# A change to a kernel

A Trainium2 kernel in raw Bass. Each change is traced through the code before it is run; then its result is given, and at the end why.

## The inputs

From the reference program:

~~~python
D_MODEL = 1024
BATCH = 1
SEQ = 256
DEPTH = 1
HEAD_DIM = 64
W_BR = D_MODEL // 2
N_BRANCH = 3
H_A = W_BR // HEAD_DIM
MOBA_BLOCK = 256
MOBA_TOPK = 3
MOBA_QCHUNK = 32
DIL_PAIRS = ((128, 1), (512, 4), (2048, 16))
N_DIL = len(DIL_PAIRS)
H_B = W_BR // HEAD_DIM
DIL_QCHUNK = 64
H_C = W_BR // HEAD_DIM
KV_C = 2
SWA_WINDOW = 128
N_BUCKETS = 32
REL_MAX_DIST = 2048
H_TOT = H_A + N_DIL * H_B + H_C
OFF_A = 0
OFF_B = H_A
OFF_C = H_A + N_DIL * H_B
EPS = 1e-6
NEG_INF = -1e30
SPLIT_SIZES = ([W_BR] * 4
               + [N_DIL * W_BR] * 3 + [W_BR]
               + [W_BR, KV_C * HEAD_DIM, KV_C * HEAD_DIM, W_BR]
               + [N_BRANCH * D_MODEL])
C_IN = int(sum(SPLIT_SIZES))
SPLIT_POINTS = [int(v) for v in np.cumsum(SPLIT_SIZES)[:-1]]
D_MIX = D_MODEL
ATTN_HEADS = (D_MIX // 2) // HEAD_DIM
ATTN_DIM = ATTN_HEADS * HEAD_DIM
CONV_DIM = D_MIX - ATTN_DIM
CONV_K = 3
IDX_HEADS = 8
IDX_DIM = 64
IDX_SCALE = (IDX_DIM ** -0.5) * (IDX_HEADS ** -0.5)
def setup_inputs(seed=0):
    out = dict(first_inputs(seed))
    for name, value in second_inputs(seed + 1).items():
        if name != "x":
            out[name + "_2"] = value
    return out
def setup_inputs(seed=0):
    import zlib
    import numpy as np
    out = dict(_drawn_inputs(seed))
    spreads = {}
    factors = {'ln_g': 3.984,
     'qk_g': 5.259,
     'sinks': 56.136,
     'norm1_g_2': 8.825,
     'q_norm_g_2': 64.0,
     'k_norm_g_2': 64.0,
     'kidx_norm_g_2': 48.888,
     'norm2_g_2': 8.0,
     'w_router_2': 3.931,
     'router_bias_2': 8.0,
     'w1_2': 3.971,
     'w3_2': 3.718,
     'w2_2': 3.7,
     'ws1_2': 3.541,
     'ws3_2': 3.36,
     'ws2_2': 3.353}
    for name, (base, spread) in spreads.items():
        noise = np.random.default_rng([zlib.crc32(name.encode()), seed]).standard_normal(out[name].shape)
        drawn = base * np.exp(spread * noise) if base else spread * noise
        out[name] = __import__('jax').numpy.asarray(drawn.astype(out[name].dtype))
    for name, factor in factors.items():
        out[name] = (out[name] * factor).astype(out[name].dtype)
    return out
~~~

## The kernel

This version passes the check below. Parts that the changes do not touch are left out, as marked.

~~~python
import math
import numpy as np
import concourse.bass as bass
from concourse import mybir
from contextlib import ExitStack
F32 = mybir.dt.float32
F32R = mybir.dt.float32r
I32 = mybir.dt.int32
ALU = mybir.AluOpType
ACT = mybir.ActivationFunctionType
AX = mybir.AxisListType
P = 128
TOK = 256
NT = TOK // P
DM = 1024
KT = DM // P
HD = 64
W_BR = 512
WK = W_BR // P
EPS = 1e-6
NEG = -1e30
TAKEN = -3e38
N_EXP = 64
ED = 256
FT = ED // P
TOP_KEYS = 64
TOPK_STEPS = 1 + 2 * TOP_KEYS // 8 + 2
SCALE = HD ** -0.5
IDX_SCALE = (64 ** -0.5) * (8 ** -0.5)
ROUTED = 2.5
NREL = 383
NREL_PAD = 384
CH = 512
N_ADA = 6 * DM // CH
C_ID, C_CAUS, C_FREQ, C_TRI, C_IOTA, C_THR_ROW = 0, 128, 384, 392, 520, 648
C_COL, C_EXP, C_THR, C_N = 776, 777, 778, 779
FAR = 1000.0
CHUNKS = (
# ... lines 39 to 48 left out
N_QP, N_KP = 20, 18
V_COLS = 512 + 1536 + 128
def units_of(n):
    b, h = n // 8, n % 8
    if b == 0:
        return [(h // 2, h // 2, h % 2, 64 * h, h)]
    if b == 1:
        return [(4 + 4 * g + h // 2, 4 + 4 * g + h // 2, h % 2, 512 + 512 * g + 64 * h, 8 + 8 * g + h)
                for g in range(3)]
    return [(16 + h // 2, 16 + h // 4, h % 2, 2048 + 64 * (h // 4), 32 + h)]
FILL = [3] * 4 + [2] * 4 + [2, 1, 2] + [2, 2, 2, 1, 1] + [0, 2, 1, 1, 1, 1, 1, 0]
SUMS = {n: 4 for n in range(1, 11)} | {16: 8}
POOL_SPLIT = ("w_in_2", 5)
SPLIT_OF = {"proj": "w_in", "out1": "w_out", "proj2": "w_in_2", "out2": "w_out_2"}
PIECES = KT // 2
# ... lines 64 to 79 left out
    for it in steps:
        if it[0] in SPLIT_OF and (SPLIT_OF[it[0]], it[1]) not in jobs:
            jobs.append((SPLIT_OF[it[0]], it[1]))
    s = []
    for it in steps:
# ... lines 85 to 89 left out
        if it[0] not in SPLIT_OF and it[0] != "branch":
# ... lines 91 to 93 left out
        if (it[0] in SPLIT_OF and it[-1] == NT - 1 and not last_gate) or (it[0] == "branch" and it[2:] == (1, 1)):
# ... lines 95 to 104 left out
def make_schedule():
    s = [("start",)]
    groups = fill_groups()
    def take(k):
        for _ in range(k):
            if groups:
                s.extend(groups.pop(0))
# ... lines 112 to 114 left out
    def modulation(k):
        for _ in range(k):
            if ada:
                _, c, part = ada.pop(0)
                s.append(("ada", c, part))
                if part == 2 and c:
                    s.append(("ada_out", c - 1))
# ... lines 122 to 162 left out
    s.append(("turn2", 1))
    for n in range(24, 32, 2):
        s += [("score", n), ("score", n + 1), ("score_rest", n), ("score_rest", n + 1)]
        if n > 24:
            s += [("flip", n - 2), ("flip", n - 1)]
        take(1)
        if n > 24:
            s += [("value", n - 2), ("value", n - 1)]
    s += [("flip", 30), ("flip", 31), ("value", 30), ("value", 31), ("mix_conv",), ("turn_branch", 3)]
    s.extend(("out2", hf, t) for hf in range(2) for t in range(NT))
    s.append(("norm", 1))
    s.append(("router",))
    return with_splits(s)
SCHEDULE = make_schedule()
RING = 2
JOBS, JOB = [], {}
LAST_STEP, FIRST_AT, LAST_AT = {}, {}, {}
def weights_used(it):
    if it[0] == "split":
        return it[1], it[2]
    return {"ada": ("w_ada", it[1]), "branch": ("w_branch", it[1])}[it[0]] if it[0] in ("ada", "branch") else None
# ... lines 184 to 194 left out
SPLITS = [k for k in JOBS if k[0] not in ("w_ada", "w_branch")]
# ... lines 196 to 198 left out
RING_OFFSET = -JOB["shared_up",] % RING
BANKED = [it for it in SCHEDULE if it[0] in SPLIT_OF or it[0] == "branch"]
RESULTS = [it[1:] if it[0] == "drain" else it for it in SCHEDULE if it[0] not in SPLIT_OF and it[0] != "branch"]
USE = {it: n for n, it in enumerate(BANKED)}
HEADS = [it[1] for it in SCHEDULE if it[0] == "score"]
UNITS = [(n, g) for n in HEADS for g in range(len(units_of(n)) if n < 24 else 1)]
UNIT = {ng: u for u, ng in enumerate(UNITS)}
N_BIAS = sum(n < 24 for n, _ in UNITS)
BIAS_SLOTS = 5
LAST_USE = {(SPLIT_OF[it[0]], it[1]): n for n, it in enumerate(BANKED) if it[0] in SPLIT_OF}
ROPE_ROWS = ((16, 25), (0, 16))
TURNED_ROWS = ((2, 3), (0, 1))
TURNS = []
# ... lines 212 to 222 left out
TURN = {it: n for n, it in enumerate(TURNS)}
NORMED = [it for it in BANKED if (it[0] == "proj" and CHUNKS[it[1]][0] in ("q", "k", "kv"))
          or (it[0] == "proj2" and CHUNKS2[it[1]][0] in ("q2", "k2", "kiwi"))]
NTH_NORM = {it: n for n, it in enumerate(NORMED)}
GATED = [it for it in BANKED if it[0] == "proj" and CHUNKS[it[1]][0] == "silu"]
NTH_GATE = {it: n for n, it in enumerate(GATED)}
SIGMOIDS = [it for it in BANKED if it[0] == "proj" and CHUNKS[it[1]][0] == "gate"]
BRANCHED = [it for it in BANKED if it[0] == "branch"]
BODY = 4
UP, DOWN = 2 * KT * ED, FT * DM
N_SMALL = 15
N_LATE = 6
NV = 2 * N_EXP
MAX_WORK = N_EXP + TOK * 8 // (P + 1)
def build(nc, a, out):
    ctx = ExitStack()
    with ctx:
        def sb(name, shape, dt=F32, stack=ctx):
            return stack.enter_context(nc.sbuf_tensor(name, shape, dt))
        sems = {}
        def S(name):
            if name not in sems:
                sems[name] = ctx.enter_context(nc.semaphore(name))
            return sems[name]
        ctx.enter_context(nc.allow_non_contiguous_dma(reason="small vectors onto partitions"))
        rel_dram = nc.dram_tensor("rel_rows", (40, NREL_PAD), F32, kind="Internal").ap()
        place_rows = nc.dram_tensor("place_rows", (NV, TOK), F32, kind="Internal").ap()
        place_cols = nc.dram_tensor("place_cols", (P, NV, 3 * NT), F32, kind="Internal").ap()
        h2_rows = nc.dram_tensor("h2_rows", (TOK, DM), F32, kind="Internal").ap()
# ... lines 252 to 268 left out
        qn = sb("qn", [P, 2, CH])
# ... lines 270 to 275 left out
        L = sb("logits", [P, 2, 3, 386], F32, attention)
        PT = sb("probsT", [P, 2, 3, 384], F32, attention)
# ... lines 278 to 286 left out
        V = sb("V", [P, NT, V_COLS], F32, first)
        O = sb("O", [P, 2, NT, W_BR], F32, first)
        OT = sb("OT", [P, WK, TOK], F32, first)
        G = sb("merged", [P, NT, DM], F32, first)
# ... lines 291 to 342 left out
        R = sb("rows2", [P, NT, 26, HD], F32, mixer)
        rt = sb("rope_tmp", [P, 4, 25, 8], F32, mixer)
        wi = sb("wi", [P, NT, 8], F32, mixer)
# ... lines 346 to 370 left out
        bank = [ctx.enter_context(nc.psum_tensor(f"bank{i}", [P, 512], F32)) for i in range(8)]
        proj_b, score_b, flip_b, value_b, turn_b = bank[0:2], bank[2:4], bank[4:6], bank[6], bank[7]
        wide_b = [turn_b, score_b[0]]
        acc_b, up_b, y_b = bank[0:4], bank[4:6], bank[6:8]
        hidden_b, turned_b = bank[4], bank[5]
        gather_b = [y_b[0], y_b[1], hidden_b, turned_b]
        block = ctx.enter_context(nc.Block())
# ... lines 378 to 391 left out
        def split_kind(name, arg):
            w = {"w_in": CHUNKS, "w_in_2": CHUNKS2}[name][arg][2] if name in ("w_in", "w_in_2") else CH
            return {CH: "k8", 256: "kv", 72: "kiwi"}[w], w
        def raw_up(buf, kh, m):
            return buf[:, UP // 2 * m:UP // 2 * (m + 1)].rearrange("p (k n) -> p k n", k=KT)[:, 4 * kh:4 * kh + 4, :]
        def logits_of(n):
            h = n - 24
            return L[:, n % 2] if n < 24 else L[:, h % 2, h // 2 % 2:h // 2 % 2 + 1]
        def bank_taken(eng, n):
            eng.wait_ge(S(f"bank_free_{n % 2}"), n // 2 + 1)
        def job_ready(eng, j):
            eng.wait_ge(S(f"ring_loaded_{j % RING}"), 16 * (2 if JOBS[j][0] == "shared_up" else 1)
                        + 16 * sum(1 for i in range(j % RING, j, RING)))
        @block.sync
        def _(sp):
            d_rows = "(p k) n -> p k n"
            def load(j):
                kind, arg = JOBS[j][0], JOBS[j][1:]
                done = S(f"ring_loaded_{j % RING}")
                if j >= RING:
# ... lines 412 to 414 left out
                    elif last[0] == "branch":
                        sp.wait_ge(S("bank_full"), USE[last] + 1)
                    elif last[0] == "split":
                        sp.wait_ge(S("w_lo"), PIECES * (SPLITS.index(last[1:3]) + 1))
# ... lines 419 to 479 left out
            def load_columns(i, r):
                v = sp.value_load(work[0:1, bass.ds(i + 1 + NV, 1)], min_val=0, max_val=NV - 1)
                sp.dma_start(col4[:, r, :].unsqueeze(1), place_cols[:, bass.ds(v, 1), :]).then_inc(S(f"columns_loaded_{r}"), 16)
            def load_entry(i, r):
                e = sp.value_load(work[0:1, bass.ds(i + 1, 1)], min_val=0, max_val=N_EXP - 1)
                for m, name in enumerate(("w1_2", "w3_2")):
                    src = a[name][0].rearrange("e (p k) n -> p e (k n)", k=KT)[:, bass.ds(e, 1), :]
                    sp.dma_start(raw[:, 1 - r % 2][:, UP // 2 * m:UP // 2 * (m + 1)].unsqueeze(1), src)\
                      .then_inc(S(f"up_loaded_{r}"), 16)
                src = a["w2_2"][0].rearrange("e (p f) n -> p e (f n)", f=FT)[:, bass.ds(e, 1), :]
                sp.dma_start(raw[:, 1 - r % 2][:, UP:].unsqueeze(1), src).then_inc(S(f"down_loaded_{r}"), 16)
                v = sp.value_load(work[0:1, bass.ds(i + 1 + NV, 1)], min_val=0, max_val=NV - 1)
                sp.dma_start(row4[:, r, :], place_rows[bass.ds(v, 1), :].to_broadcast([P, TOK])).then_inc(S(f"row_loaded_{r}"), 16)
                load_columns(i + 2, (r + 2) % BODY)
# ... lines 494 to 517 left out
            def inverse_root(width, count, ready, nth, done):
                gp.wait_ge(S(ready), nth)
                gp.tensor_scalar(msum[:, 0:width], msum[:, 0:width], 1.0 / count, EPS, ALU.mult, ALU.add)\
                  .then_inc(S("mean_eps"), 1)
                inverse_root.n += 1
                gp.wait_ge(S("mean_eps"), inverse_root.n)
                gp.tensor_tensor(rstd[:, 0:width], msum[:, 0:width], half_neg[:, 0:width], ALU.pow)\
                  .then_inc(S(done), 1)
# ... lines 526 to 571 left out
            def make_pick(i, r, loads):
                gp.wait_ge(S("consts_loaded"), 16)
                gp.wait_ge(S(f"columns_loaded_{r}"), 16 * loads)
                if not (isinstance(i, int) and i < 2):
                    gp.wait_ge(S("tokens_product"), i - 1)
                gp.sem_inc(S("picks_begun"), 1)
                for t in range(NT):
                    gp.tensor_scalar(pick[:, r % 2, t, :], consts[:, C_IOTA:C_IOTA + P], col4[:, r, t:t + 1], None, ALU.is_equal)\
                      .then_inc(S("pick_ready"), 1)
            def gather_rows(i, r):
                gp.wait_ge(S("h2_stored"), 16 * NT)
                gp.wait_ge(S("tokens_ready"), i + 1)
                if not (isinstance(i, int) and i < 2):
                    gp.wait_ge(S("rows_turned_in_1"), i - 1)
                gp.sem_inc(S("gathers_begun"), 1)
                gp.indirect_dma_start(out=xg[:, r % 2, :], out_offset=None, in_=h2_rows,
                                      in_offset=bass.IndirectOffsetOnAxis(ap=tok[:, r, 0:1], axis=0))\
                  .then_inc(S(f"rows_gathered_{r}"), 16)
# ... lines 590 to 609 left out
        def _(act):
            def x_square(x, t, nth):
                if nth >= 1:
                    act.wait_ge(S("x_rstd"), nth)
                    act.wait_ge(S("x_scaled"), nth)
                act.activation(spare[:, 0:DM], x[:, t, :], ACT.Square, accum_out=msum[:, 0:1]).then_inc(S("x_squared"), 1)
            def round_turned_x(it):
                for t in range(NT):
                    for q in range(2):
                        n = 2 * t + q
                        act.wait_ge(S("turn_free"), TURN[it + (t, q)] + 1)
                        act.activation(a_parts[0][:, 4 * q:4 * q + 4, t * P:(t + 1) * P],
                                       turned_x[n % 2].rearrange("p (b n) -> p b n", b=4), ACT.Copy)\
                           .then_inc(S("a_hi"), 1)
# ... lines 624 to 626 left out
            for it in RESULTS:
# ... lines 628 to 661 left out
                if it[0] in ("proj", "proj2"):
# ... lines 663 to 665 left out
                    if it in NTH_NORM:
# ... lines 667 to 669 left out
                        if m >= 1:
                            act.wait_ge(S("head_sums"), m)
                        act.activation(sq[:, 0:w], ps[:, 0:w], ACT.Square).then_inc(S("squared"), 1)
                    if kind in ("v", "v2", "xc"):
                        t = it[2]
                        o = {"v": lambda: V[:, t, dst:dst + 512], "v2": lambda: V2[:, t, :],
                             "xc": lambda: xcT[:, 2 * t:2 * t + 2, :].rearrange("p c n -> p (c n)")}[kind]()
                        act.wait_ge(S("bank_full"), n + 1)
                        act.activation(o, ps[:, :], ACT.Copy).then_inc(S(f"bank_free_{n % 2}"), 1)
                    if kind in ("silu", "gate"):
                        act.wait_ge(S("bank_full"), n + 1)
                        if kind == "gate":
# ... lines 682 to 684 left out
                            act.activation(gates[:, m % 2, :], ps[:, :], ACT.Tanh, scale=0.5)\
                               .then_inc(S(f"bank_free_{n % 2}"), 1)
                        else:
                            m = NTH_GATE[it]
                            if m >= 1:
                                bank_taken(act, USE[GATED[m - 1]])
                            act.activation(egate[:, :], ps[:, :], ACT.Tanh, scale=0.5).then_inc(S("gate_tanh"), 1)
                if it[0] == "turn":
                    k = TURN[it]
# ... lines 694 to 707 left out
                if it[0] == "turn_branch":
                    i = it[1]
                    dst = OT if i < 3 else a_parts[0][:, WK:2 * WK, :]
                    for t in range(NT):
                        k = TURN[it + (t,)]
                        act.wait_ge(S("turned"), k + 1)
                        if i in (1, 2) and t == 0:
                            act.wait_ge(S("bank_full"), USE[("branch", i - 1, 1, 1)] + 1)
                        act.activation(dst[:, :, t * P:(t + 1) * P],
                                       turn_b[:, :].rearrange("p (b n) -> p b n", b=4), ACT.Copy,
                                       scale=0.5 if i < 3 else 1.0).then_inc(S("turn_free" if i < 3 else "a_hi"), 1)
                if it[0] == "turn_merged":
                    for t in range(NT):
                        for q in range(2):
                            act.wait_ge(S("turned"), TURN[it + (t, q)] + 1)
                            act.activation(a_parts[0][:, 4 * q:4 * q + 4, t * P:(t + 1) * P],
                                           wide_b[q][:, :].rearrange("p (b n) -> p b n", b=4), ACT.Copy, scale=0.5)\
                               .then_inc(S("a_hi"), 1)
                if it[0] == "turn2":
                    for g in TURNED_ROWS[it[1]]:
                        for t in range(NT):
                            act.wait_ge(S("turned"), TURN[it + (g, t)] + 1)
                            nb = 4 if g < 3 else 1
                            act.activation(T2[:, 4 * g:4 * g + nb, t * P:(t + 1) * P],
                                           turn_b[:, 0:P * nb].rearrange("p (b n) -> p b n", b=nb), ACT.Copy,
                                           scale=SCALE if g == 0 else 1.0).then_inc(S("turn_free"), 1)
                if it[0] == "angles":
                    act.wait_ge(S("angles_ready"), 1)
# ... lines 736 to 753 left out
                if it[0] == "flip":
# ... lines 755 to 757 left out
                    for g in range(ng):
                        u = UNIT[n, g]
                        act.wait_ge(S("flipped"), u + 1)
                        if i >= 2:
                            act.wait_ge(S("value_product"), 2 * (i - 1))
                        act.activation(PT[:, i % 2, g, :], flip_b[u % 2][:, 0:384], ACT.Copy).then_inc(S("probsT"), 1)
                if it[0] == "router":
                    act.wait_ge(S("router_args"), 2)
                    act.activation(rexp[:, :, :, :], rarg[:, :, :, :], ACT.Exp).then_inc(S("router_exp"), 1)
            for t in range(NT):
                for q in range(2):
                    act.wait_ge(S("h2_turned"), 2 * t + q + 1)
                    act.activation(h2[:, t, q * CH:(q + 1) * CH], bank[2 * t + q][:, :], ACT.Copy).then_inc(S("h2_copied"), 1)
            for f in range(FT):
                act.wait_ge(S(f"shared_up_{f}"), 1)
                act.activation(hs[:, f, :], up_b[f][:, 0:TOK], ACT.Silu).then_inc(S(f"shared_silu_{f}"), 1)
            def round_rows(i):
                for q in range(2):
                    act.wait_ge(S(f"rows_turned_in_{q}"), i + 1)
                    act.activation(xe_hi[:, 4 * q:4 * q + 4, :], y_b[q][:, :].rearrange("p (b n) -> p b n", b=4), ACT.Copy)\
                       .then_inc(S(f"x_hi_ready_{q}"), 1)
            def round_up_weights(r, kh, m):
                act.activation(up_hi[:, r % 2, 4 * kh:4 * kh + 4, m, :], raw_up(raw[:, 1 - r % 2, :], kh, m), ACT.Copy)\
                   .then_inc(S("up_hi"), 1)
# ... lines 782 to 814 left out
        def _(dve):
            n_scaled = 0
            def x_scale(x, t):
                nonlocal n_scaled
                dve.wait_ge(S("x_rstd"), n_scaled + 1)
                dve.tensor_scalar(xn, x[:, t, :], rstd[:, 0:1], None, ALU.mult).then_inc(S("x_scaled"), 1)
                n_scaled += 1
            def bc(ap2, n):
                return ap2.unsqueeze(2).to_broadcast([ap2.shape[0], ap2.shape[1], n])
            n_gt = 0
            for it in RESULTS:
# ... lines 826 to 835 left out
                    def rest_of_x(n):
                        t, q = n // 2, n % 2
                        dve.wait_ge(S("a_hi"), (0 if kind0 == "start" else 8) + n + 1)
                        sl = (slice(None), slice(4 * q, 4 * q + 4), slice(t * P, (t + 1) * P))
                        dve.tensor_tensor(a_parts[1][sl], turned_x[n % 2].rearrange("p (b n) -> p b n", b=4),
                                          a_parts[0][sl].bitcast(F32), ALU.subtract).then_inc(S("a_lo"), 1)
# ... lines 842 to 905 left out
                if it == ("turn_branch", 3):
                    for t in range(NT):
                        dve.wait_ge(S("a_hi"), 14 + t + 1)
                        sl = (slice(None), slice(WK, 2 * WK), slice(t * P, (t + 1) * P))
                        dve.tensor_tensor(a_parts[1][sl], turn_b[:, :].rearrange("p (b n) -> p b n", b=4),
                                          a_parts[0][sl].bitcast(F32), ALU.subtract).then_inc(S("turn_free"), 1)
                if kind0 in ("proj", "proj2"):
                    n, t = USE[it], it[2]
# ... lines 914 to 916 left out
                    if it in NTH_NORM:
# ... lines 918 to 922 left out
                        dve.tensor_reduce(msum[:, 0:nh], sq[:, 0:nh * HD].rearrange("p (h d) -> p h d", d=HD),
                                          AX.X, ALU.add).then_inc(S("head_sums"), 1)
                        dve.wait_ge(S("head_rstd"), m + 1)
                        heads = ps[:, 0:nh * HD].rearrange("p (h d) -> p h d", d=HD)
                        r8 = bc(rstd[:, 0:nh], HD)
                        if kind in ("q", "k"):
                            if m >= 2:
                                dve.wait_ge(S("turned"), TURN[("turn",) + NORMED[m - 2][1:]] + 1)
                            dve.tensor_tensor(qn[:, m % 2, :].rearrange("p (h d) -> p h d", d=HD), heads, r8, ALU.mult)\
                               .then_inc(free, 1)
                        elif kind == "kv":
                            dve.wait_ge(S("turned"), TURN[("turn",) + NORMED[m - 2][1:]] + 1)
                            o = qn[:, m % 2, 0:256].rearrange("p (g c d) -> p g c d", g=2, c=2)
                            for c in range(2):
                                dve.tensor_tensor(o[:, :, c, :], heads, r8, ALU.mult).then_inc(S("kv_step"), 1)
                            dve.tensor_copy(V[:, t, 2048:2176], ps[:, 128:256]).then_inc(free, 1)
                        else:
                            gi = {"q2": 0, "k2": 1, "kiwi": 2}[kind]
                            o = R[:, t, dst:dst + nh, :]
                            dve.tensor_tensor(o, heads, r8, ALU.mult).then_inc(S("r2_step"), 1)
                            n_gt += 1
                            dve.wait_ge(S("r2_step"), n_gt)
                            gains = g2[:, gi:gi + 1, :].to_broadcast([P, nh, HD])
                            if kind == "kiwi":
                                dve.tensor_copy(wi[:, t, :], ps[:, 64:72]).then_inc(S("wi_ready"), 1)
                            dve.tensor_tensor(o, o, gains, ALU.mult).then_inc(free, 1)
                    elif kind in ("v", "v2", "xc"):
                        pass
                    elif kind == "qi":
                        dve.wait_ge(S("bank_full"), n + 1)
                        dve.tensor_copy(R[:, t, dst:dst + 8, :], ps[:, :].rearrange("p (h d) -> p h d", d=HD))\
                           .then_inc(free, 1)
                    elif kind == "gate":
                        pass
                    elif kind == "silu":
                        dve.wait_ge(S("gate_tanh"), NTH_GATE[it] + 1)
                        if dst == 2:
                            dve.wait_ge(S("turned"), TURN["turn_branch", 0, t] + 1)
                        dve.scalar_tensor_tensor(out=O[:, dst % 2, t, :], in0=egate[:, :], scalar=1.0, in1=ps[:, :],
                                                 op0=ALU.add, op1=ALU.mult).then_inc(free, 1)
                    else:
                        v = ps[:, :].rearrange("p (c n) -> p c n", c=2)
# ... lines 965 to 1049 left out
                        dve.tensor_tensor(o, o, turn_b[:, :], ALU.add).then_inc(S("turn_free"), 1)
# ... lines 1051 to 1056 left out
                if kind0 in ("score", "score_rest"):
# ... lines 1058 to 1062 left out
                    for g in range(0 if kind0 == "score" else 2, min(2, ng) if kind0 == "score" else ng):
# ... lines 1064 to 1075 left out
                        ps = score_b[u % 2]
                        dve.tensor_tensor(buf[:, g, 0:P], ps[:, 0:P], add[0], ALU.add).then_inc(S("logits_half"), 1)
                        dve.tensor_tensor(buf[:, g, P + 1:3 * P + 1], ps[:, P:3 * P], add[1], ALU.add)\
                           .then_inc(S("logits"), 1)
                if kind0 == "score_rest":
                    if sink:
                        h = n - 16
                        for t in range(NT):
                            at = (P, 3 * P + 1)[t]
                            dve.tensor_copy(buf[:, 0, at:at + 1], sinks[:, h:h + 1]).then_inc(S("sink_set"), 1)
                        dve.wait_ge(S("sink_set"), 2 * h + 2)
                    dve.wait_ge(S("logits"), UNIT[n, ng - 1] + 1)
                    if i >= 2:
                        dve.wait_ge(S("probs"), 2 * i - 2)
                    for t in range(NT):
                        lo, w = (0, P + sink) if t == 0 else (P + 1, 2 * P + sink)
                        dve.tensor_reduce(nmax[:, i % 4, t:t + 1], buf[:, 0:ng, lo:lo + w],
                                          AX.XY, ALU.max, negate=True).then_inc(S("maxed"), 1)
                if kind0 == "flip":
                    i = HEADS.index(it[1])
                    dve.wait_ge(S("probs"), 2 * i + 2)
                    if i >= 2:
                        dve.wait_ge(S("valued"), 2 * i - 2)
                    dve.reciprocal(rden[:, i % 4, :], den[:, i % 4, :]).then_inc(S("rden_ready"), 1)
                if kind0 == "value":
                    n = it[1]
                    i = HEADS.index(n)
                    dve.wait_ge(S("rden_ready"), i + 1)
                    for t in range(NT):
                        dve.wait_ge(S("value_product"), 2 * i + 2)
                        ps = value_b[:, 128 * (i % 2) + 64 * t:128 * (i % 2) + 64 * t + 64]
                        if n < 24:
                            o = O[:, n // 8 % 2, t, HD * (n % 8):HD * (n % 8) + HD]
                            if n % 8 == 0 and t == 0:
                                c = [k for k, ch in enumerate(CHUNKS) if ch[0] == "silu"][n // 8]
                                bank_taken(dve, USE["proj", c, 1])
                            dve.scalar_tensor_tensor(out=o, in0=ps, scalar=rden[:, i % 4, t:t + 1], in1=o,
                                                     op0=ALU.mult, op1=ALU.mult).then_inc(S("valued"), 1)
                        else:
                            o = O2[:, t, HD * (n - 24):HD * (n - 24) + HD]
                            dve.tensor_scalar(o, ps, rden[:, i % 4, t:t + 1], None, ALU.mult).then_inc(S("valued"), 1)
                if kind0 in ("angles", "rope"):
                    step = S(kind0 + "_step")
                    k = 6 * NT if it == ("rope", 1) else 0
                    def chain(ins):
                        nonlocal k
                        ins.then_inc(step, 1)
                        k += 1
                        dve.wait_ge(step, k)
# ... lines 1125 to 1147 left out
                if kind0 == "rope":
                    dve.wait_ge(S("trig_ready"), 1)
                    r0, r1 = ROPE_ROWS[it[1]]
                    nr = r1 - r0
                    for t in range(NT):
                        bank_taken(dve, USE["proj2", (1, 3)[it[1]], t])
                    for t in range(NT):
                        lo, hi = R[:, t, r0:r1, 0:8], R[:, t, r0:r1, 8:16]
                        cos = trig[:, t, 0:1, :].to_broadcast([P, nr, 8])
# ... lines 1157 to 1165 left out
                if kind0 == "index":
                    h = it[1]
                    dve.wait_ge(S("relu_done"), h + 1)
                    dve.wait_ge(S("wi_ready"), 2)
                    for t, (lo, w) in enumerate(((0, P), (P, 2 * P))):
                        o = score[:, lo:lo + w]
# ... lines 1172 to 1182 left out
                    def chain(ins):
                        nonlocal k
                        ins.then_inc(step, 1)
                        k += 1
                        dve.wait_ge(step, k)
# ... lines 1188 to 1205 left out
                    def chain(ins):
                        nonlocal k
                        ins.then_inc(step, 1)
                        k += 1
                        dve.wait_ge(step, k)
# ... lines 1211 to 1265 left out
            def take_tokens(i, r):
                dve.wait_ge(S("tokens_product"), i + 1)
                dve.tensor_copy(gcol[:, r, :], hidden_b[:, 0:1]).then_inc(S("gates_ready"), 1)
                dve.tensor_copy(tok[:, r, :], hidden_b[:, 1:2]).then_inc(S("tokens_ready"), 1)
            def rest_of_rows(i):
                for q in range(2):
                    dve.wait_ge(S(f"x_hi_ready_{q}"), i + 1)
                    sl = slice(4 * q, 4 * q + 4)
                    dve.tensor_tensor(xe_lo[:, sl, :], y_b[q][:, :].rearrange("p (b n) -> p b n", b=4),
                                      xe_hi[:, sl, :].bitcast(F32), ALU.subtract).then_inc(S(f"x_lo_ready_{q}"), 1)
            def rest_of_up_weights(i, r, kh, m):
                dve.wait_ge(S("up_hi"), 4 * i + 2 * kh + m + 1)
                dve.tensor_tensor(up_lo[:, r % 2, 4 * kh:4 * kh + 4, m, :], raw_up(raw[:, 1 - r % 2, :], kh, m),
                                  up_hi[:, r % 2, 4 * kh:4 * kh + 4, m, :].bitcast(F32), ALU.subtract)\
                   .then_inc(S("up_lo"), 1)
# ... lines 1281 to 1324 left out
        def _(pe):
            PASSES = ((0, 0), (0, 1), (1, 0))
            def turn_bank(k):
                if k >= 1:
                    pe.wait_ge(S("turn_free"), k)
            def wide_bank(k, n):
                if k >= 1 and (n == 0 or k >= 2):
                    pe.wait_ge(S("turn_free"), k if n == 0 else k - 1)
            def use_bank(n):
                if n >= 2:
                    bank_taken(pe, n - 2)
                return proj_b[n % 2]
            for it in SCHEDULE:
# ... lines 1338 to 1389 left out
                if kind0 == "branch":
# ... lines 1391 to 1394 left out
                    if hf == 0 and t == 0:
                        job_ready(pe, j)
                        pe.wait_ge(S("turn_free"), TURN["turn_branch", i, 1] + 1)
                    wv = view(j, "k4")
                    for k in range(WK):
# ... lines 1400 to 1402 left out
                if kind0 == "turn":
                    _, c, t = it
                    k = TURN[it]
                    m = NTH_NORM["proj", c, t]
                    bank_taken(pe, USE["proj", c, t])
                    turn_bank(k)
                    nb = 2 if CHUNKS[c][0] == "kv" else 4
                    for b in range(nb):
                        mm = pe.transpose(turn_b[:, b * P:(b + 1) * P], qn[:, m % 2, b * P:(b + 1) * P], ident)
                    mm.then_inc(S("turned"), 1)
                if kind0 == "turn_branch":
                    i = it[1]
                    pe.wait_ge(S("valued"), 2 * (8 * i + 8))
                    for t in range(NT):
                        turn_bank(TURN[it + (t,)])
                        for b in range(4):
                            src = O[:, i % 2, t, b * P:(b + 1) * P] if i < 3 else O2[:, t, b * P:(b + 1) * P]
                            mm = pe.transpose(turn_b[:, b * P:(b + 1) * P], src, ident)
                        mm.then_inc(S("turned"), 1)
                if kind0 == "turn_merged":
                    bank_taken(pe, USE["branch", 2, 1, 0])
                    bank_taken(pe, USE["branch", 2, 1, 1])
                    for t in range(NT):
                        for q in range(2):
                            n = 2 * t + q
                            wide_bank(TURN[it + (t, q)], n)
                            for b in range(4):
                                k = 4 * q + b
                                mm = pe.transpose(wide_b[n % 2][:, b * P:(b + 1) * P], G[:, t, k * P:(k + 1) * P], ident)
                            mm.then_inc(S("turned"), 1)
                if kind0 == "turn2":
                    pe.wait_ge(S("rows_ready"), NT * (it[1] + 1))
                    for g in TURNED_ROWS[it[1]]:
                        for t in range(NT):
                            turn_bank(TURN[it + (g, t)])
                            for b in range(4 if g < 3 else 1):
                                r0 = 8 * g + 2 * b
                                mm = pe.transpose(turn_b[:, b * P:(b + 1) * P],
                                                  R[:, t, r0:r0 + 2, :].rearrange("p h d -> p (h d)"), ident)
                            mm.then_inc(S("turned"), 1)
                if kind0 == "ada_out":
                    c = it[1]
# ... lines 1445 to 1450 left out
                    else:
                        for k in range(KT):
                            mm = pe.matmul(turn_b[HD * hf:HD * hf + HD, k:k + 1], acc[:, k:CH:KT], ones[:, 0:1],
                                           start=True, stop=True)
                    mm.then_inc(S("turned"), 1)
                if kind0 in ("score", "score_rest"):
                    n = it[1]
# ... lines 1458 to 1490 left out
                if kind0 == "flip":
                    n = it[1]
                    i = HEADS.index(n)
                    for g in range(len(units_of(n)) if n < 24 else 1):
                        u = UNIT[n, g]
                        pe.wait_ge(S("probs"), 2 * i + 2)
                        if u >= 2:
                            pe.wait_ge(S("probsT"), u - 1)
                        for b, lo in enumerate((0, P + 1, 2 * P + 1)):
                            mm = pe.transpose(flip_b[u % 2][:, b * P:(b + 1) * P], logits_of(n)[:, g, lo:lo + P], ident)
                        mm.then_inc(S("flipped"), 1)
                if kind0 == "value":
                    n = it[1]
                    i = HEADS.index(n)
                    ng = len(units_of(n)) if n < 24 else 1
                    pe.wait_ge(S("probsT"), UNIT[n, ng - 1] + 1)
                    if n in (0, 8, 16):
                        c = {0: 2, 8: 12, 16: 15}[n]
# ... lines 1509 to 1511 left out
                    if n == 24:
                        bank_taken(pe, USE["proj2", 4, 1])
                    if i >= 1:
                        pe.wait_ge(S("valued"), 2 * i)
                    for t in range(NT):
                        o = value_b[:, 128 * (i % 2) + 64 * t:128 * (i % 2) + 64 * t + 64]
                        parts = [(g, kb) for g in range(ng) for kb in range(t + 1)]
                        for z, (g, kb) in enumerate(parts):
                            v = V[:, kb, units_of(n)[g][3]:units_of(n)[g][3] + HD] if n < 24 \
                                else V2[:, kb, HD * (n - 24):HD * (n - 24) + HD]
                            lo = 0 if t == 0 else P + P * kb
                            mm = pe.matmul(o, PT[:, i % 2, g, lo:lo + P], v, start=(z == 0), stop=(z == len(parts) - 1))
                        mm.then_inc(S("value_product"), 1)
                if kind0 == "router":
                    pe.wait_ge(S("turn_free"), TURN["norm", 1, 1, 1] + 1)
                    pe.wait_ge(S("late_loaded"), 16 * N_LATE)
                    for t in range(NT):
# ... lines 1529 to 1532 left out
            def up(w1, w3, f):
                for m, w in enumerate((w1, w3)):
                    for k in range(KT):
                        mm = pe.matmul(up_b[f][:, m * TOK:(m + 1) * TOK], w[:, k, f:ED:FT], xT[:, k, :],
                                       start=(k == 0), stop=(k == KT - 1))
                mm.then_inc(S(f"shared_up_{f}"), 1)
            def down(w2, f, first_of_all):
                for t in range(NT):
                    for hf in range(2):
                        mm = pe.matmul(acc_b[2 * t + hf][:, :], hT[:, f, t * P:(t + 1) * P], w2[:, f, hf * CH:hf * CH + CH],
                                       start=first_of_all, stop=False, skip_group_check=True)
                return mm
# ... lines 1545 to 1584 left out
            def find_tokens(i, r):
                pe.wait_ge(S("pick_ready"), NT * i + NT)
                for t in range(NT):
                    mm = pe.matmul(hidden_b[:, 0:2], pick[:, r % 2, t, :], col4[:, r, NT + 2 * t:NT + 2 * t + 2],
                                   start=(t == 0), stop=(t == 1))
                mm.then_inc(S("tokens_product"), 1)
            def turn_rows(r, loads):
                pe.wait_ge(S(f"rows_gathered_{r}"), 16 * loads)
                for q in range(2):
                    for b in range(4):
                        k = 4 * q + b
                        mm = pe.transpose(y_b[q][:, b * P:(b + 1) * P], xg[:, r % 2, k * P:(k + 1) * P], ident)
                    mm.then_inc(S(f"rows_turned_in_{q}"), 1)
            def scatter(hf, n):
                pe.wait_ge(S(f"y_lo_{hf}"), n)
                for t in range(NT):
                    for part in (y_hi, y_lo):
                        mm = pe.matmul(acc_b[2 * t + hf][:, :], put[:, t * P:(t + 1) * P],
                                       part[:, hf * CH:hf * CH + CH], start=False, stop=False, skip_group_check=True)
                return mm
            DOWN_PASSES = [(f, 0, z) for f in range(FT) for z in range(2)] + [(f, 1, 0) for f in range(FT)]
# ... lines 1606 to 1660 left out
def rel_bucket(dist):
    dist = np.maximum(dist, 0)
    ratio = (np.log(np.maximum(dist, 1).astype(np.float32) / np.float32(16)) / np.float32(math.log(2048 / 16)))
    large = np.minimum(16 + (ratio * np.float32(16)).astype(np.int32), 31)
    return np.where(dist < 16, dist, large)
# ... lines 1666 to 1689 left out
_INS = ["x", "ln_g", "w_in", "qk_g", "sinks", "w_branch", "w_out", "rel_bias", "c_2", "positions_2", "norm1_g_2",
        "norm2_g_2", "w_ada_2", "b_ada_2", "w_in_2", "conv_w_2", "q_norm_g_2", "k_norm_g_2", "kidx_norm_g_2",
        "w_out_2", "w_router_2", "router_bias_2", "w1_2", "w3_2", "w2_2", "ws1_2", "ws3_2", "ws2_2"]
def kernel(**inputs):
# ... lines 1694 to 1699 left out
    for name, value in given.items():
        v = np.ascontiguousarray(value)
        arrays[f"in_{name}_dram"] = v
        args[name] = nc.dram_tensor(f"in_{name}_dram", v.shape, mybir.dt.from_np(v.dtype), kind="ExternalInput").ap()
    out = nc.dram_tensor("out_0_dram", (1, TOK, DM), F32, kind="ExternalOutput").ap()
# ... lines 1705 to 1708 left out
~~~

## The check

Each version is built for the chip and then run in the instruction-level simulator with its race detector on. The run must end, and the outputs must be finite and agree with the reference within bounds. A version can fail by a data race, a semaphore race, a deadlock, NaN or inf, wrong values, a read of memory that it has not written, or a refusal by the build. The simulator fills memory that was never written with NaN and refuses most reads of bytes that still belong to an earlier tile.

## Change 1, to the kernel above

~~~diff
--- before.py
+++ after.py
@@ -163,12 +163,12 @@
     s.append(("turn2", 1))
     for n in range(24, 32, 2):
         s += [("score", n), ("score", n + 1), ("score_rest", n), ("score_rest", n + 1)]
+        if n > 26:
+            s += [("value", n - 4), ("value", n - 3)]
         if n > 24:
             s += [("flip", n - 2), ("flip", n - 1)]
         take(1)
-        if n > 24:
-            s += [("value", n - 2), ("value", n - 1)]
-    s += [("flip", 30), ("flip", 31), ("value", 30), ("value", 31), ("mix_conv",), ("turn_branch", 3)]
+    s += [("flip", 30), ("flip", 31)] + [("value", n) for n in range(28, 32)] + [("mix_conv",), ("turn_branch", 3)]
     s.extend(("out2", hf, t) for hf in range(2) for t in range(NT))
     s.append(("norm", 1))
     s.append(("router",))
@@ -371,6 +371,7 @@
         bank = [ctx.enter_context(nc.psum_tensor(f"bank{i}", [P, 512], F32)) for i in range(8)]
         proj_b, score_b, flip_b, value_b, turn_b = bank[0:2], bank[2:4], bank[4:6], bank[6], bank[7]
         wide_b = [turn_b, score_b[0]]
+        rows_b = [turn_b, value_b]
         acc_b, up_b, y_b = bank[0:4], bank[4:6], bank[6:8]
         hidden_b, turned_b = bank[4], bank[5]
         gather_b = [y_b[0], y_b[1], hidden_b, turned_b]
@@ -397,6 +398,12 @@
         def logits_of(n):
             h = n - 24
             return L[:, n % 2] if n < 24 else L[:, h % 2, h // 2 % 2:h // 2 % 2 + 1]
+        def value_of(n, t):
+            at = 128 * (n % 2) + 64 * t
+            return (value_b if n < 24 else rows_b[1 - n % 2])[:, at:at + 64]
+        def probsT_of(n):
+            h = n - 24
+            return PT[:, n % 2] if n < 24 else PT[:, h % 2, h // 2 % 2:h // 2 % 2 + 1]
         def bank_taken(eng, n):
             eng.wait_ge(S(f"bank_free_{n % 2}"), n // 2 + 1)
         def job_ready(eng, j):
@@ -670,6 +677,26 @@
                         if m >= 1:
                             act.wait_ge(S("head_sums"), m)
                         act.activation(sq[:, 0:w], ps[:, 0:w], ACT.Square).then_inc(S("squared"), 1)
+                        t = it[2]
+                        if kind in ("q", "k", "kv") and m >= 2:
+                            act.wait_ge(S("turned"), TURN[("turn",) + NORMED[m - 2][1:]] + 1)
+                        if kind in ("q", "k"):
+                            act.activation(qn[:, m % 2, :], ps[:, :], ACT.Copy).then_inc(S("rows_copied"), 1)
+                        elif kind == "kv":
+                            act.activation(qn[:, m % 2, 256:384], ps[:, 0:128], ACT.Copy).then_inc(S("rows_copied"), 1)
+                            act.activation(V[:, t, 2048:2176], ps[:, 128:256], ACT.Copy).then_inc(S("v_copied"), 1)
+                        else:
+                            nh = w // HD
+                            act.activation(R[:, t, dst:dst + nh, :], ps[:, 0:w].rearrange("p (h d) -> p h d", d=HD), ACT.Copy)\
+                               .then_inc(S("rows_copied"), 1)
+                            if kind == "kiwi":
+                                act.activation(wi[:, t, :], ps[:, 64:72], ACT.Copy).then_inc(S("wi_ready"), 1)
+                        act.wait_ge(S("rows_copied"), m + 1)
+                        if kind == "kv":
+                            act.wait_ge(S("v_copied"), t + 1)
+                        if kind == "kiwi":
+                            act.wait_ge(S("wi_ready"), t + 1)
+                        act.sem_inc(S(f"bank_free_{n % 2}"), 1)
                     if kind in ("v", "v2", "xc"):
                         t = it[2]
                         o = {"v": lambda: V[:, t, dst:dst + 512], "v2": lambda: V2[:, t, :],
@@ -729,7 +756,7 @@
                             act.wait_ge(S("turned"), TURN[it + (g, t)] + 1)
                             nb = 4 if g < 3 else 1
                             act.activation(T2[:, 4 * g:4 * g + nb, t * P:(t + 1) * P],
-                                           turn_b[:, 0:P * nb].rearrange("p (b n) -> p b n", b=nb), ACT.Copy,
+                                           rows_b[t][:, 0:P * nb].rearrange("p (b n) -> p b n", b=nb), ACT.Copy,
                                            scale=SCALE if g == 0 else 1.0).then_inc(S("turn_free"), 1)
                 if it[0] == "angles":
                     act.wait_ge(S("angles_ready"), 1)
@@ -759,8 +786,8 @@
                         u = UNIT[n, g]
                         act.wait_ge(S("flipped"), u + 1)
                         if i >= 2:
-                            act.wait_ge(S("value_product"), 2 * (i - 1))
-                        act.activation(PT[:, i % 2, g, :], flip_b[u % 2][:, 0:384], ACT.Copy).then_inc(S("probsT"), 1)
+                            act.wait_ge(S("value_product"), 2 * (i - 1) if n < 24 else max(48, 2 * (i - 3)))
+                        act.activation(probsT_of(n)[:, g, :], flip_b[u % 2][:, 0:384], ACT.Copy).then_inc(S("probsT"), 1)
                 if it[0] == "router":
                     act.wait_ge(S("router_args"), 2)
                     act.activation(rexp[:, :, :, :], rarg[:, :, :, :], ACT.Exp).then_inc(S("router_exp"), 1)
@@ -923,29 +950,24 @@
                         dve.tensor_reduce(msum[:, 0:nh], sq[:, 0:nh * HD].rearrange("p (h d) -> p h d", d=HD),
                                           AX.X, ALU.add).then_inc(S("head_sums"), 1)
                         dve.wait_ge(S("head_rstd"), m + 1)
-                        heads = ps[:, 0:nh * HD].rearrange("p (h d) -> p h d", d=HD)
                         r8 = bc(rstd[:, 0:nh], HD)
+                        dve.wait_ge(S("rows_copied"), m + 1)
                         if kind in ("q", "k"):
-                            if m >= 2:
-                                dve.wait_ge(S("turned"), TURN[("turn",) + NORMED[m - 2][1:]] + 1)
-                            dve.tensor_tensor(qn[:, m % 2, :].rearrange("p (h d) -> p h d", d=HD), heads, r8, ALU.mult)\
-                               .then_inc(free, 1)
+                            o = qn[:, m % 2, :].rearrange("p (h d) -> p h d", d=HD)
+                            dve.tensor_tensor(o, o, r8, ALU.mult).then_inc(S("normed"), 1)
                         elif kind == "kv":
-                            dve.wait_ge(S("turned"), TURN[("turn",) + NORMED[m - 2][1:]] + 1)
                             o = qn[:, m % 2, 0:256].rearrange("p (g c d) -> p g c d", g=2, c=2)
-                            for c in range(2):
-                                dve.tensor_tensor(o[:, :, c, :], heads, r8, ALU.mult).then_inc(S("kv_step"), 1)
-                            dve.tensor_copy(V[:, t, 2048:2176], ps[:, 128:256]).then_inc(free, 1)
+                            heads = qn[:, m % 2, 256:384].rearrange("p (h d) -> p h d", d=HD)
+                            dve.tensor_tensor(o[:, :, 0, :], heads, r8, ALU.mult).then_inc(S("kv_step"), 1)
+                            dve.tensor_tensor(o[:, :, 1, :], heads, r8, ALU.mult).then_inc(S("normed"), 1)
                         else:
                             gi = {"q2": 0, "k2": 1, "kiwi": 2}[kind]
                             o = R[:, t, dst:dst + nh, :]
-                            dve.tensor_tensor(o, heads, r8, ALU.mult).then_inc(S("r2_step"), 1)
+                            dve.tensor_tensor(o, o, r8, ALU.mult).then_inc(S("r2_step"), 1)
                             n_gt += 1
                             dve.wait_ge(S("r2_step"), n_gt)
                             gains = g2[:, gi:gi + 1, :].to_broadcast([P, nh, HD])
-                            if kind == "kiwi":
-                                dve.tensor_copy(wi[:, t, :], ps[:, 64:72]).then_inc(S("wi_ready"), 1)
-                            dve.tensor_tensor(o, o, gains, ALU.mult).then_inc(free, 1)
+                            dve.tensor_tensor(o, o, gains, ALU.mult).then_inc(S("normed"), 1)
                     elif kind in ("v", "v2", "xc"):
                         pass
                     elif kind == "qi":
@@ -1103,7 +1125,7 @@
                     dve.wait_ge(S("rden_ready"), i + 1)
                     for t in range(NT):
                         dve.wait_ge(S("value_product"), 2 * i + 2)
-                        ps = value_b[:, 128 * (i % 2) + 64 * t:128 * (i % 2) + 64 * t + 64]
+                        ps = value_of(n, t)
                         if n < 24:
                             o = O[:, n // 8 % 2, t, HD * (n % 8):HD * (n % 8) + HD]
                             if n % 8 == 0 and t == 0:
@@ -1149,8 +1171,10 @@
                     dve.wait_ge(S("trig_ready"), 1)
                     r0, r1 = ROPE_ROWS[it[1]]
                     nr = r1 - r0
-                    for t in range(NT):
-                        bank_taken(dve, USE["proj2", (1, 3)[it[1]], t])
+                    dve.wait_ge(S("normed"), NTH_NORM["proj2", (1, 3)[it[1]], 1] + 1)
+                    if it[1] == 0:
+                        for t in range(NT):
+                            bank_taken(dve, USE["proj2", 0, t])
                     for t in range(NT):
                         lo, hi = R[:, t, r0:r1, 0:8], R[:, t, r0:r1, 8:16]
                         cos = trig[:, t, 0:1, :].to_broadcast([P, nr, 8])
@@ -1404,7 +1428,7 @@
                     _, c, t = it
                     k = TURN[it]
                     m = NTH_NORM["proj", c, t]
-                    bank_taken(pe, USE["proj", c, t])
+                    pe.wait_ge(S("normed"), m + 1)
                     turn_bank(k)
                     nb = 2 if CHUNKS[c][0] == "kv" else 4
                     for b in range(nb):
@@ -1432,12 +1456,12 @@
                             mm.then_inc(S("turned"), 1)
                 if kind0 == "turn2":
                     pe.wait_ge(S("rows_ready"), NT * (it[1] + 1))
-                    for g in TURNED_ROWS[it[1]]:
+                    for z, g in enumerate(TURNED_ROWS[it[1]]):
                         for t in range(NT):
-                            turn_bank(TURN[it + (g, t)])
+                            wide_bank(TURN[it + (g, t)], 2 * z + t)
                             for b in range(4 if g < 3 else 1):
                                 r0 = 8 * g + 2 * b
-                                mm = pe.transpose(turn_b[:, b * P:(b + 1) * P],
+                                mm = pe.transpose(rows_b[t][:, b * P:(b + 1) * P],
                                                   R[:, t, r0:r0 + 2, :].rearrange("p h d -> p (h d)"), ident)
                             mm.then_inc(S("turned"), 1)
                 if kind0 == "ada_out":
@@ -1512,15 +1536,17 @@
                     if n == 24:
                         bank_taken(pe, USE["proj2", 4, 1])
                     if i >= 1:
-                        pe.wait_ge(S("valued"), 2 * i)
-                    for t in range(NT):
-                        o = value_b[:, 128 * (i % 2) + 64 * t:128 * (i % 2) + 64 * t + 64]
+                        pe.wait_ge(S("valued"), 2 * i if n < 25 else 2 * i - 2)
+                    if n == 25:
+                        pe.wait_ge(S("turn_free"), TURN["turn2", 1, 1, 1] + 1)
+                    for t in range(NT):
+                        o = value_of(n, t)
                         parts = [(g, kb) for g in range(ng) for kb in range(t + 1)]
                         for z, (g, kb) in enumerate(parts):
                             v = V[:, kb, units_of(n)[g][3]:units_of(n)[g][3] + HD] if n < 24 \
                                 else V2[:, kb, HD * (n - 24):HD * (n - 24) + HD]
                             lo = 0 if t == 0 else P + P * kb
-                            mm = pe.matmul(o, PT[:, i % 2, g, lo:lo + P], v, start=(z == 0), stop=(z == len(parts) - 1))
+                            mm = pe.matmul(o, probsT_of(n)[:, g, lo:lo + P], v, start=(z == 0), stop=(z == len(parts) - 1))
                         mm.then_inc(S("value_product"), 1)
                 if kind0 == "router":
                     pe.wait_ge(S("turn_free"), TURN["norm", 1, 1, 1] + 1)
~~~

### Trace

1. The hunks in the diff's order.
- make_schedule: values of the last eight heads move one pair later. For n = 28 and 30, `value n-4, n-3` precedes `flip n-2, n-1`, and the tail is flip 30, 31, then values 28 to 31.
- PSUM names: `rows_b = [turn_b, value_b]`, banks 7 and 6.
- Helpers: `value_of` and `probsT_of`, the latter with four PT slots for n >= 24.
- ACT norm: copies the raw rows from `ps` to qn, R, V and wi, then adds one to `bank_free`. New semaphores are `rows_copied` and `v_copied`.
- ACT turn2: reads `rows_b[t]`.
- ACT flip: writes `probsT_of(n)` with a new `value_product` threshold.
- DVE norm: multiplies in place in SBUF and increments `normed`.
- DVE value: reads `value_of(n, t)`.
- DVE rope: waits on `normed`, and for rope 0 on the banks of proj2 0.
- PE turn: waits on `normed`.
- PE turn2: `wide_bank` and `rows_b[t]`.
- PE value: `valued` threshold 2i or 2i-2, an extra `turn_free` wait at n = 25, and new operands.

2. The schedule's tail, written out with the ordinary fills omitted:
- n=24: scores 24, 25.
- n=26: scores 26, 27; flips 24, 25.
- n=28: scores 28, 29; values 24, 25; flips 26, 27.
- n=30: scores 30, 31; values 26, 27; flips 28, 29.
- end: flips 30, 31; values 28, 29, 30, 31; mix_conv; turn_branch 3.
The bodies of with_splits and part of make_schedule are left out. The visible part of with_splits walks the steps in order. HEADS follows the score steps, so the last eight have indices 24 to 31 provided the 24 earlier heads precede them. The constant 48 in the ACT threshold and PE's 2*(8*3+8) = 64 at turn_branch 3 both agree with two `valued` increments per head.

3. Are the four PT slots reused safely? Head 24 has h=0 and slot [0,0]; 25 has [1,0]; 26 has [0,1]; 27 has [1,1]; 28 returns to [0,0]. ACT's flip 28 waits `value_product` >= max(48, 50) = 50, so both products of head 24 are complete. Flip 31 waits 56, which covers head 27. Flip 24 waits 48, which covers all first-mixer heads. The three-unit dimension of PT holds both indices 0 and 1. Closed by the new threshold.

4. Can PE overwrite a value bank that DVE is reading? Head 24 goes to rows_b[1], value_b, columns 0 to 127. Head 25 goes to rows_b[0], turn_b, columns 128 to 255. Head 26 returns to value_b, and PE waits `valued` >= 2*26-2 = 50, meaning head 24 is evacuated. Head 25 waits 48 and also `turn_free` for turn2's last use. Consecutive heads are in different banks, so PE writing 25 while DVE reads 24 causes no bank collision, which the Trainium skill's PSUM page frames by bank and quadrant. Turn_branch 3 waits `valued` >= 64 before reusing turn_b. That pairing is ordered.

5. Does DVE's own in-order stream satisfy its waits after the reordering? The flip branch on DVE is absent from the diff:
`if i >= 2: dve.wait_ge(S("valued"), 2 * i - 2)`, followed by `dve.reciprocal(rden[:, i % 4, :], ...)`.
The printed increments of `valued` are DVE's own, one per t in its value branch, hence two per head.
- Flip 24 needs 46 and flip 25 needs 48. Heads 0 to 23 give 48, so both pass.
- Flip 26 needs 50. Values 24 and 25 precede it and the count can reach 52. Flip 27 needs 52, which passes exactly.
- Flip 28 needs 54, with values 26 and 27 before it giving 56. Flip 29 needs 56, which passes exactly.
- Flip 30 needs 58. No value has been inserted since head 27, so the count stays 56.
The increments to 57 and 58 come from value 28, which RESULTS places after flips 30 and 31. DVE cannot reach them while waiting.

6. Could another engine or the old order rescue that wait? Before the change, values 28 and 29 were in the n=30 trip, giving 60 before flip 30 (58) and flip 31 (60), so the old order met the wait. Now PE can do flips 30 and 31 once `probs` and `probsT` allow. It can issue value 28 (needs `valued` 54) and value 29 (56), then blocks at value 30, needing 58. ACT's transposed copies for flips 30 and 31 wait on `flipped` and on `value_product` 54 and 56, which PE has met; those copies do not increment `valued`. RESULTS filters banked matmul steps out but leaves flips and values in SCHEDULE order. DVE therefore waits at 56 for its own later instruction.

7. Could the normalisation changes fail earlier? For q and k, ACT waits `turned` of norm m-2 before copying into qn[m%2]. It increments `rows_copied`, and DVE waits m+1 before its in-place multiply. PE's transpose waits `normed` m+1. This carries the removed DVE wait through ACT.
For kv, ACT writes qn columns 256:384, and DVE reads those and writes 0:256, so the strips are disjoint. V columns 2048:2176 and wi are copied once each, and ACT waits for their completion before `sem_inc` on the bank. ScalarE's queue is strict FIFO according to the Trainium skill's PSUM page, so Square precedes the copies in issue; the release itself follows waits on completion increments of the later copies.
DVE no longer reads `ps` for these kinds.

8. Does moving the `turned` wait to ACT create an earlier cycle? ACT supplies `turn_free` for turns, so the wait is safe only if the earlier turns' results precede proj m. The interleaving in fill_groups and with_splits is left out, so this remains undecided and gives no finding.

9. Is R ordered for rope? For the q2, k2 and kiwi kinds, ACT writes R, DVE scales it under `rows_copied`, and the gain multiply waits `r2_step`. Rope waits on `normed` for tile 1 of chunk 1 or 3; DVE issues these in order, so tile 0 is included. The q-index rows come by DVE's direct copy and keep `bank_free` for chunk 0. The wait at `wi_ready` 2 still receives two increments, now from ACT. Nothing is missing in the printed lines.

10. Is turn2 safe with two banks? Its order is (g first, t0), (g first, t1), (g second, t0), (g second, t1), numbered 0 to 3. `wide_bank` at number 0 waits for all earlier turns, and number 2 or 3 waits k-1 frees, covering the use two back in the same bank. Number 1 enters value_b without its own wait on number 0, and is in another bank. Whether all values from the first mixer have been read by then depends on the left-out order; turn_branch 2 waits `valued` 48 if it precedes. No fault is established.

11. The four-deep den and rden slots: rden slot 28%4 = 0 is rewritten at flip 28, after value 24 in the same DVE stream. The stale threshold for flip 30 is stricter than this four-slot reuse needs, yet it still executes.

12. Weighing: the PT and value banks are guarded, and the two open order questions rest on unseen lines. The certain fault is DVE's flip 30 waiting for `valued` 58 when only 56 can precede it. It holds on every schedule, so the forecast is a run that stops with DVE blocked and PE and ACT starving behind it.

Verdict before the run: it deadlocks (chance of passing: 3 in 100).

### Result

The version deadlocked.

~~~text
DeadlockException: Deadlock detected!
simulate(): machine quiescent with 26 timeline(s) still parked — deadlock:
  core 0 I-2083: parked on SemWait { wait: SyncWait { sync_type: semaphore, id: 176, ant_name: Some("turned"), wait_mode: sem_ge_imm, wait_value: Some(59), wait_reg: None }, receive_overhead_ns: 8 }
  core 0 I-237: parked on SemWait { wait: SyncWait { sync_type: semaphore, id: 104, ant_name: Some("w_lo"), wait_mode: sem_ge_imm, wait_value: Some(140), wait_reg: None }, receive_overhead_ns: 0 }
  core 0 I-4006: parked on SemWait { wait: SyncWait { sync_type: semaphore, id: 217, ant_name: Some("valued"), wait_mode: sem_ge_imm, wait_value: Some(58), wait_reg: None }, receive_overhead_ns: 7 }
  core 0 I-7389: parked on SemWait { wait: SyncWait { sync_type: semaphore, id: 217, ant_name: Some("valued"), wait_mode: sem_ge_imm, wait_value: Some(58), wait_reg: None }, receive_overhead_ns: 29 }
  core 0 I-945: parked on SemWait { wait: SyncWait { sync_type: semaphore, id: 144, ant_name: Some("x_squared"), wait_mode: sem_ge_imm, wait_value: Some(5), wait_reg: None }, receive_overhead_ns: 35 }
[cut]
~~~

## Trying a fix

Step 5 found it: I-4006 and I-7389 park on `valued` 58, matching DVE's flip 30 and PE's value 30 (2i-2). Slot `rden[:, i % 4, :]` needs only head i-4 read, hence 2i-6 for the last eight heads: 54 and 56 at flips 30 and 31.

~~~diff
--- before.py
+++ after.py
@@ -1118,5 +1118,5 @@
                     dve.wait_ge(S("probs"), 2 * i + 2)
                     if i >= 2:
-                        dve.wait_ge(S("valued"), 2 * i - 2)
+                        dve.wait_ge(S("valued"), 2 * i - 2 if it[1] < 24 else 2 * i - 6)
                     dve.reciprocal(rden[:, i % 4, :], den[:, i % 4, :]).then_inc(S("rden_ready"), 1)
                 if kind0 == "value":
~~~

At flips 30 and 31 DVE has issued 56 increments of `valued`, so 54 and 56 are met; value 28 then frees PE's value 30. Each wait still covers the last reader of its `rden` slot. The main risk is a fault hidden behind the stop: the earlier `bank_free` from ACT may weaken a guard in a left-out line, for instance that of `rstd`, and the tail after value 28 has not run. Chance of passing: 80 in 100.

The patched version passed the check.

The pass confirms that the `valued` wait at the late flips was the fault, and that the tail after value 28 runs; it shows nothing of a chip, on which the patched version was not run. The patch cures the fault and gives up no part of the change. The looser `2 * i - 6` would also serve the slots for n < 24, from i = 4 on, where the patch keeps the stricter `2 * i - 2`.

## Why change 1 failed

The deciding rule comes from the code: an in-order stream cannot wait for its own later increment. Before the change, values 28 and 29 preceded flip 30, so the count was 60 there and the unchanged flip wait was met. A chip would hang as well (not run); the Trainium skill's page on debugging hangs lists unsatisfiable semaphore waits as a cause.

The trace in hindsight. The forecast was right. Step 5 decided it, and step 6 correctly placed PE at value 30 on the same threshold, which fits the second parked wait.

One side remark is loose: step 2 counts ACT's constant 48 as evidence for `valued`, but that threshold is on `value_product`, which also rises by two per head; nothing in the forecast rests on it. Steps 8 and 10 left the turn order and the first mixer's values open because the deciding lines are left out; the patched version keeps those edits and passes, so in the simulator neither fails. Step 11 rightly saw that the four-slot reuse needs less than the old threshold, which is what the patch uses. No second fault was named, and the run showed none.

To carry over. When a schedule is reordered to run one stage further behind another, recompute every wait in the branches the diff leaves alone, and check that each threshold can be reached: where the waiting engine makes the increments itself, from those issued earlier in its own stream; where another engine makes them, from those that do not depend on what the waiting engine does after the wait.
